# A change to a kernel

A Trainium2 kernel in Tile. Each change is traced through the code before it is run; then its result is given, and at the end why.

## The inputs

From the reference program:

~~~python
D_MODEL = 1024
BATCH = 1
SEQ = 1024
DEPTH = 1
N_BRANCH = 3
MIX_W = D_MODEL // 2
RWKV_HEAD = 64
RWKV_HEADS = MIX_W // RWKV_HEAD
RWKV_DECAY_RANK = 64
RWKV_A_RANK = 64
RWKV_G_RANK = 128
RWKV_GN_EPS = RWKV_HEAD * 1e-5
S5_GROUP = 16
S5_GROUPS = MIX_W // S5_GROUP
S5_STATE = 64
GLA_HEADS = 4
GLA_DV = MIX_W // GLA_HEADS
GLA_DK = GLA_DV // 2
GLA_GATE_RANK = 16
GLA_GATE_NORM = 16.0
GLA_CHUNK = 64
N_MEM = 256
XA_HEADS = 4
XA_HEAD = D_MODEL // XA_HEADS
D_FF = 2816
CONV_W = 3
NORM_EPS = 1e-6
RWKV_SIZES = (MIX_W, MIX_W, MIX_W, RWKV_DECAY_RANK, RWKV_A_RANK, RWKV_G_RANK)
RWKV_COLS = 3 * MIX_W + RWKV_DECAY_RANK + RWKV_A_RANK + RWKV_G_RANK
S5_COLS = MIX_W
GLA_SIZES = (GLA_HEADS * GLA_DK, GLA_HEADS * GLA_DK, MIX_W, GLA_GATE_RANK, MIX_W)
GLA_COLS = 2 * GLA_HEADS * GLA_DK + 2 * MIX_W + GLA_GATE_RANK
GATE_COLS = N_BRANCH * D_MODEL
IN_SIZES = (RWKV_COLS, S5_COLS, GLA_COLS, GATE_COLS)
N_IN = RWKV_COLS + S5_COLS + GLA_COLS + GATE_COLS
~~~

The reference program's inputs, by name, type and shape:

~~~text
x: float32 [1, 1024, 1024]
mem: float32 [1, 256, 1024]
norm_mix: float32 [1, 1024]
w_in: float32 [1, 1024, 6928]
rw_mu: float32 [1, 1792]
rw_w0: float32 [1, 512]
rw_w_up: float32 [1, 64, 512]
rw_a0: float32 [1, 512]
rw_a_up: float32 [1, 64, 512]
rw_g_up: float32 [1, 128, 512]
rw_k_k: float32 [1, 512]
rw_k_a: float32 [1, 512]
rw_r_k: float32 [1, 8, 64]
rw_ln_w: float32 [1, 512]
rw_ln_b: float32 [1, 512]
s5_a_re: float32 [1, 32, 64]
s5_a_im: float32 [1, 32, 64]
s5_b_re: float32 [1, 32, 64, 16]
s5_b_im: float32 [1, 32, 64, 16]
s5_c_re: float32 [1, 32, 16, 64]
s5_c_im: float32 [1, 32, 16, 64]
s5_d: float32 [1, 32, 16]
s5_log_step: float32 [1, 32]
s5_w_glu: float32 [1, 512, 512]
s5_b_glu: float32 [1, 512]
gla_gk_up: float32 [1, 16, 256]
gla_gk_b: float32 [1, 256]
gla_norm: float32 [1, 128]
w_branch: float32 [1, 3, 512, 1024]
w_out: float32 [1, 1024, 1024]
norm_mem: float32 [1024]
norm_xattn: float32 [1, 1024]
xa_wq: float32 [1, 1024, 1024]
xa_wkv: float32 [1, 1024, 2048]
xa_wo: float32 [1, 1024, 1024]
norm_ffn: float32 [1, 1024]
ffn_w_up: float32 [1, 1024, 5632]
ffn_conv: float32 [1, 3, 5632]
ffn_conv_b: float32 [1, 5632]
ffn_w_down: float32 [1, 2816, 1024]
norm_final: float32 [1024]
~~~

## The kernel

This version passes the check below. Parts that the changes do not touch are left out, as marked.

~~~python
import math
from contextlib import ExitStack
import concourse.bass as bass
import concourse.tile as tile
from concourse import mybir
from concourse._compat import with_exitstack
from concourse.masks import make_identity
F32 = mybir.dt.float32
F32R = mybir.dt.float32r
I32 = mybir.dt.int32
AF = mybir.ActivationFunctionType
ALU = mybir.AluOpType
AX = mybir.AxisListType.X
PSUM = bass.MemoryType.PSUM
# ... lines 15 to 32 left out
class Trunk:
    def __init__(self, ctx, tc, A, out):
        self.ctx, self.tc, self.nc, self.A, self.out = ctx, tc, tc.nc, A, out
# ... lines 36 to 41 left out
    def setup(self):
        nc, ctx, A = self.nc, self.ctx, self.A
        self.cp = cp = self.pool(ctx, "const")
# ... lines 45 to 48 left out
        self.ident = cp.tile([128, 128], F32, name="ident")
        make_identity(nc, self.ident)
        self.ones_bd = cp.tile([128, 128], F32, name="ones_bd")
# ... lines 52 to 54 left out
        self.m_strict = cp.tile([128, 64], F32, name="m_strict")
        self.m_incl = cp.tile([128, 64], F32, name="m_incl")
# ... lines 57 to 62 left out
        self.m_bd = cp.tile([128, 128], F32, name="m_bd")
        nc.vector.memset(self.m_bd[:], 0.0)
        for h in range(2):
            s = slice(h * 64, h * 64 + 64)
            nc.vector.tensor_copy(self.m_bd[s, s], self.m_incl[s, :])
        self.m_scan = cp.tile([128, 512], F32, name="m_scan")
        nc.vector.memset(self.m_scan[:], 1.0)
        nc.vector.memset(self.m_scan[:].rearrange("p (c t) -> p c t", t=64)[:, :, 63:64], 0.0)
        self.half_pi = cp.tile([128, 1], F32, name="half_pi")
        nc.vector.memset(self.half_pi[:], math.pi / 2)
    def vectors(self):
        nc, cp, A = self.nc, self.cp, self.A
# ... lines 75 to 78 left out
        self.vc = cp.tile([128, o], F32, name="vc")
        self.cv = cp.tile([128, 176], F32, name="cv")
        nc.sync.dma_start(self.vc[:], A["cols"])
        self.omu = cp.tile([128, 14], F32, name="omu")
        self.omka = cp.tile([128, 4], F32, name="omka")
# ... lines 84 to 114 left out
        hk = [(h, u) for h in range(halves) for u in range(KB // 4)]
        for h, u in hk if by_half else sorted(hk, key=lambda x: x[1]):
            w = us[u]
            for k in range(u * 4, u * 4 + 4):
                self.mm3(ps[:, h * 512:h * 512 + N], w[0][:, k % 4, :], w[1][:, k % 4, :],
                         rhs(k, h, 0), rhs(k, h, 1), k == 0, k == KB - 1)
        return ps
    def fm_pair(self, wap, j, rhs, KB):
        ps = self.psd.tile([128, 1024], F32, tag="d", name="ps_fm")
        for q in range(2):
            c = (j + q) * 128
            us = self.fm_units(wap[:, c:c + 128], KB)
            for k in range(KB):
                w = us[k // 4]
                self.mm3(ps[:, q * 512:q * 512 + 512], w[0][:, k % 4, :], w[1][:, k % 4, :], rhs(k, 0), rhs(k, 1), k == 0, k == KB - 1)
        return ps
    def tm_block(self, wap, lhs, KB, tts, evac, alt=False):
        n = wap.shape[1]
        ku = 512 // n if n <= 256 else 2 if n <= 272 else 1
        us = [self.wunit(wap[u * ku * 128:(u + 1) * ku * 128, :], ku, n) for u in range(KB // ku)]
        for i in range(0, len(tts), 4):
            part = tts[i:i + 4]
            if alt and i:
                o = [self.psm.tile([128, 512], F32, tag="m", name="ps_tm")[:, :n] for _ in part]
            else:
                ps = [self.psd.tile([128, 1024], F32, tag="d", name="ps_tm") for _ in range(-(-len(part) // 2))]
                o = [ps[j // 2][:, (j % 2) * 512:(j % 2) * 512 + n] for j in range(len(part))]
            for u, w in enumerate(us):
                for j, tt in enumerate(part):
                    for k in range(u * ku, u * ku + ku):
                        self.mm3(o[j], lhs(k, tt, 0), lhs(k, tt, 1), w[0][:, k % ku, :], w[1][:, k % ku, :], k == 0, k == KB - 1)
            for j, tt in enumerate(part):
                evac(tt, o[j])
    def new_T(self, pool, name):
        return {(k, l): pool.tile([128, T], F32R, tag=f"b{k}_{l}", name=f"{name}{k}_{l}") for k in range(8) for l in range(2)}
    def rsqrt_small(self, p, x, scale, eps, n, cols, rows=128):
        v = self.nc.vector
        t = lambda nm, dt=F32: p.tile([rows, cols], dt, tag="rs" + nm, name="rs_" + nm, bufs=n)
        xe, y, b, i = t("x"), t("y"), t("b"), t("i", I32)
        v.tensor_scalar(xe[:], x, float(scale), float(eps), op0=ALU.mult, op1=ALU.add)
        v.tensor_scalar(i[:], xe[:].bitcast(I32), 1, None, op0=ALU.logical_shift_right)
        v.tensor_scalar(y[:].bitcast(I32), i[:], -1.0, float(0x5f3759df), op0=ALU.mult, op1=ALU.add)
        for _ in range(3):
            v.tensor_tensor(b[:], y[:], y[:], op=ALU.mult)
            v.scalar_tensor_tensor(b[:], xe[:], -0.5, b[:], op0=ALU.mult, op1=ALU.mult)
            v.scalar_tensor_tensor(y[:], b[:], 1.5, y[:], op0=ALU.add, op1=ALU.mult)
        return y
    def const(self, val):
        if val not in self.consts:
            t = self.cp.tile([128, 1], F32, name=f"c{len(self.consts)}")
            self.nc.vector.memset(t[:], val)
            self.consts[val] = t
        return self.consts[val][:]
    def norm_tile(self, p, xt, rs):
        h = p.tile([128, D], F32, tag="hn", name="hn", bufs=5)
        self.nc.vector.tensor_scalar(h[:], xt, rs, None, op0=ALU.mult)
        return h
    def sumsq(self, p, xt, ss):
        sq = p.tile([128, D], F32, tag="sq", name="sq", bufs=1)
        self.nc.scalar.activation(sq[:], xt, AF.Square, accum_out=ss)
    def to_fm(self, hs, gain, dst, whole=None):
        nc = self.nc
        n = len(hs) * 128
        for k in range(8):
            ps = self.psm.tile([128, 512], F32, tag="m", name="ps_t")
            for i, h in enumerate(hs):
                nc.tensor.transpose(ps[:, i * 128:i * 128 + 128], h[:, k * 128:k * 128 + 128], self.ident[:])
            g = self.v(gain, k)
            nc.scalar.mul(dst(k, 0), ps[:, :n], g)
            nc.vector.scalar_tensor_tensor(dst(k, 1), ps[:, :n], g, dst(k, 0).bitcast(F32), op0=ALU.mult, op1=ALU.subtract)
            if whole:
                nc.scalar.mul(whole(k), ps[:, :n], g)
    def start(self, pool):
        self.hT = self.new_T(pool, "hT")
        with ExitStack() as c2:
            p = self.pool(c2, "nrm")
            def load(src):
                t = p.tile([128, D], F32, tag="xt", name="xt", bufs=8)
                self.nc.sync.dma_start(t[:], src)
                return t
            def scales(xs):
                n = len(xs)
                ss = p.tile([128, 4], F32, tag="ss", name="ss", bufs=2)
                for i, xt in enumerate(xs):
                    self.sumsq(p, xt[:], ss[:, i:i + 1])
                return self.rsqrt_small(p, ss[:, :n], 1 / D, EPS, 3, n)
            def norm(xs, gain, dst):
                rs = scales(xs)
                self.to_fm([self.norm_tile(p, xt[:], rs[:, i:i + 1]) for i, xt in enumerate(xs)], gain, dst)
            raw = [p.tile([128, 2, 256], F32, name=f"memT{u}") for u in range(4)]
            other_vectors = self.vectors()
            us = []
            for u in range(4):
                self.nc.sync.dma_start(raw[u][:], self.A["memT"][u * 256:u * 256 + 256, :].rearrange("(k p) t -> p k t", p=128))
                if u < 2:
                    us.append(self.wunit(self.A["xa_wkv"][0][u * 512:u * 512 + 512, :128], 4, 128))
            self.mT = {(k, l): p.tile([128, 256], F32R, name=f"mT{k}{l}") for k in range(8) for l in range(2)}
            for k in range(8):
                g, t = self.v("nmem", k), raw[k // 2][:, k % 2]
                self.nc.scalar.mul(self.mT[k, 0][:], t, g)
                self.nc.vector.scalar_tensor_tensor(self.mT[k, 1][:], t, g, self.mT[k, 0][:].bitcast(F32), op0=ALU.mult, op1=ALU.subtract)
            self.kvp, self.keys = p, []
            xs = []
            def load_x():
                for _ in range(4):
                    xs.append(load(self.A["x"][0, len(xs) * 128:len(xs) * 128 + 128, :]))
            def norm_half(h):
                norm(xs[h * 4:h * 4 + 4], "nmix", lambda k, l: self.hT[k, l][:, h * 512:h * 512 + 512])
            self.kv_k(0, us)
            load_x()
            self.kv_k(1)
            self.kv_k(2)
            self.kv_k(3)
            load_x()
            norm_half(0)
            self.mrs = scales([load(self.A["mem"][0, tt * 128:tt * 128 + 128, :]) for tt in range(2)])
            self.kv_v(0)
            norm_half(1)
            ones = p.tile([128, 128], F32, name="ones")
            self.nc.gpsimd.memset(ones[:], 1.0)
            mrb = p.tile([128, 256], F32, name="mrb")
            dg = p.tile([128, 256], F32, name="dg")
            for i in range(2):
                self.nc.vector.tensor_scalar(dg[:, i * 128:i * 128 + 128], self.ident[:], self.mrs[:, i:i + 1], None, op0=ALU.mult)
            ps = self.psm.tile([128, 512], F32, tag="m", name="ps_rb")
            self.nc.tensor.matmul(ps[:, :256], ones[:], dg[:], start=True, stop=True)
            self.nc.scalar.copy(mrb[:], ps[:, :256])
            for j, o in enumerate(self.keys):
                self.nc.vector.tensor_tensor(o[:], o[:], mrb[:], op=ALU.mult)
                self.nc.gpsimd.dma_start(self.d_k[j * 128:j * 128 + 128, :], o[:])
            for j in range(1, 4):
                self.kv_v(j)
            other_vectors()
    def h_rhs(self, k, h, l):
        return self.hT[k, l][:, h * 512:h * 512 + 512]
    def h_lhs(self, k, tt, l):
        return self.hT[k, l][:, tt * 128:tt * 128 + 128]
    def cmul(self, p, outr, outi, ar, ai, br, bi, shape, eng=None):
        e = eng or self.nc.vector
        t1 = p.tile([128] + shape, F32, tag="cm1", name="cm1")
        t2 = p.tile([128] + shape, F32, tag="cm2", name="cm2")
        e.tensor_tensor(t1[:], ar, br, op=ALU.mult)
        e.tensor_tensor(t2[:], ai, bi, op=ALU.mult)
        e.tensor_tensor(outr, t1[:], t2[:], op=ALU.subtract)
        t3 = p.tile([128] + shape, F32, tag="cm1", name="cm3")
        t4 = p.tile([128] + shape, F32, tag="cm2", name="cm4")
        e.tensor_tensor(t3[:], ar, bi, op=ALU.mult)
        e.tensor_tensor(t4[:], ai, br, op=ALU.mult)
        e.tensor_tensor(outi, t3[:], t4[:], op=ALU.add)
    def exp_exact(self, p, x, n, name):
        v = self.nc.vector
        xc, k, r, q = (p.tile([128, n], F32, name=f"{name}_{i}") for i in "xkrq")
        v.tensor_scalar(xc[:], x, -87.0, 88.0, op0=ALU.max, op1=ALU.min)
        v.tensor_scalar(k[:], xc[:], 1.0 / math.log(2.0), MAGIC, op0=ALU.mult, op1=ALU.add)
        v.tensor_scalar(k[:], k[:], MAGIC, None, op0=ALU.subtract)
        v.scalar_tensor_tensor(r[:], k[:], -LN2HI, xc[:], op0=ALU.mult, op1=ALU.add)
        v.scalar_tensor_tensor(r[:], k[:], -LN2LO, r[:], op0=ALU.mult, op1=ALU.add)
        v.tensor_scalar(q[:], r[:], 1.0 / 5040, None, op0=ALU.mult)
        for c in (1 / 720, 1 / 120, 1 / 24, 1 / 6, 0.5, 1.0):
            v.scalar_tensor_tensor(q[:], q[:], float(c), r[:], op0=ALU.add, op1=ALU.mult)
        v.tensor_scalar(q[:], q[:], 1.0, None, op0=ALU.add)
        ik = p.tile([128, n], I32, name=f"{name}_i")
        v.tensor_scalar(ik[:], k[:], 127.0, 8388608.0, op0=ALU.add, op1=ALU.mult)
        v.tensor_tensor(q[:], q[:], ik[:].bitcast(F32), op=ALU.mult)
        return q
    def s5(self, c1, pk, fill):
        nc, A, v = self.nc, self.A, self.nc.vector
        self.ys5 = self.dr.tile([MW, T], F32, name="ys5")
        KD = self.dr.tile([32, 16, 240], F32, name="s5_k")
        UD = self.dr.tile([MW, 8, 128], F32, name="s5_u")
        with c1:
            po = self.pool(c1, "s5o")
            YT = [po.tile([128, T], F32, name=f"s5yt{b}") for b in range(4)]
            with ExitStack() as c2:
                p = self.pool(c2, "s5p")
                self.s5_states(p, pk, YT, KD, UD, fill)
                fill(13)
            with ExitStack() as c2:
                p = self.pool(c2, "s5g")
                H = [[p.tile([128, T], F32R, name=f"s5h{b}{l}") for l in range(2)] for b in range(4)]
                for b in range(4):
                    for h in range(2):
                        s = slice(h * 512, h * 512 + 512)
# ... lines 298 to 305 left out
    def s5_states(self, p, pk, YT, KD, UD, fill):
        nc, A, v = self.nc, self.A, self.nc.vector
        ident = self.ident
        ar, ai, lst, dcol = (pk[:, o:o + n] for o, n in ((0, 16), (16, 16), (32, 16), (48, 4)))
        B, C = ([pk[:, o + i * 256:o + i * 256 + 256].rearrange("p (g c) -> p g c", g=16) for i in range(2)] for o in (52, 564))
# ... lines 311 to 327 left out
        sn, cs = f("sn"), f("cs")
        nc.scalar.activation(sn[:], r[:], AF.Sin)
# ... lines 330 to 335 left out
        v.tensor_tensor(pw(1, 1), mag[:], sn[:], op=ALU.mult)
# ... lines 337 to 373 left out
        S = p.tile([128, 2, 8, 129], F32, name="s5s")
        v.memset(S[:, :, :, 0:1], 0.0)
        YG = p.tile([128, 8, 256], F32, name="s5yg")
        for hf in range(2):
# ... lines 378 to 388 left out
            for qd in range(2):
                g0 = hf * 8 + qd * 4
                gs = slice(g0, g0 + 4)
# ... lines 392 to 414 left out
            def kernels(qd):
                g0 = hf * 8 + qd * 4
                gs = slice(g0, g0 + 4)
# ... lines 418 to 447 left out
            gs8 = slice(hf * 8, hf * 8 + 8)
# ... lines 449 to 459 left out
            for d in range(7):
                w = 1 << d
                step(slice(2 * w - 1, 128, 2 * w), slice(w - 1, 128, 2 * w), d)
            for d in range(5, -1, -1):
                w = 1 << d
                n = len(range(3 * w - 1, 128, 2 * w))
                step(slice(3 * w - 1, 128, 2 * w), slice(2 * w - 1, 2 * w - 1 + 2 * w * (n - 1) + 1, 2 * w), d)
# ... lines 467 to 500 left out
    def gla(self):
        nc, A, v = self.nc, self.A, self.nc.vector
        self.ygla = self.dr.tile([MW, T], F32, name="ygla")
        W = A["w_in"][0]
        with ExitStack() as c1:
# ... lines 506 to 538 left out
            for hp in range(2):
# ... lines 540 to 546 left out
                for h in range(2):
# ... lines 548 to 561 left out
                    for j in range(2):
                        s = slice(j * 64, j * 64 + 64)
                        cs = slice(h * 8, h * 8 + 8)
# ... lines 565 to 570 left out
                for c4 in range(4):
                    cs = slice(c4 * 4, c4 * 4 + 4)
# ... lines 573 to 588 left out
                    for i in range(4):
                        c = c4 * 4 + i
                        if c < 15:
                            nc.scalar.mul(Us[:, i, :], ps[:, i * 128:i * 128 + 128], P[:, c + 1:c + 2])
# ... lines 593 to 618 left out
                for c4 in range(4):
                    cs = slice(c4 * 4, c4 * 4 + 4)
# ... lines 621 to 626 left out
                    for h in range(2):
                        ts = slice(c4 * 256, c4 * 256 + 256)
# ... lines 629 to 633 left out
    def mixed(self, blk, out):
        nc = self.nc
        ps = self.fm_block(self.A["w_in"][0][:, blk * 128:blk * 128 + 128], self.h_rhs, 8)
        nc.scalar.mul(out[:], ps[:], self.omu[:, blk:blk + 1])
        nc.vector.scalar_tensor_tensor(out[:, 1:], ps[:, :T - 1], self.v("mu", blk), out[:, 1:], op0=ALU.mult, op1=ALU.add)
    def rw_setup(self, p):
        nc, A = self.nc, self.A
# ... lines 641 to 645 left out
        self.rw_pc = p.tile([128, 4, 2, 16], F32, name="rw_pc")
# ... lines 647 to 653 left out
    def rw1(self, p, after):
        nc, A, v = self.nc, self.A, self.nc.vector
# ... lines 656 to 664 left out
        for i in range(2):
            s, o = slice(i * 64, i * 64 + 64), slice(64 - i * 64, 128 - i * 64)
# ... lines 667 to 671 left out
        def lowrank(i, fs, ts, ps):
            s = slice(i * 64, i * 64 + 64)
# ... lines 674 to 678 left out
        for pr in range(4):
            rkv = []
            fs = slice(pr * 128, pr * 128 + 128)
# ... lines 682 to 685 left out
            for hf in range(2):
                ts = slice(hf * 512, hf * 512 + 512)
# ... lines 688 to 699 left out
                for h in range(2):
                    v.tensor_copy(self.rw_pc[64:128, pr, h, hf * 8:hf * 8 + 8], pc[h * 64:h * 64 + 64, :])
# ... lines 702 to 724 left out
                nc.gpsimd.dma_start(self.d_r[pr * 128:pr * 128 + 128, ts], AR[:, 1, :])
                for i, src in enumerate((AR[:, 0, :], g[:], c[:], vv)):
                    ps = self.psm.tile([128, 512], F32, tag="m", name="ps_tm")
                    for j in range(4):
                        nc.tensor.transpose(ps[:, j * 128:j * 128 + 128], src[:, j * 128:j * 128 + 128], self.ident[:])
                    tm = p.tile([128, 512], F32, tag="tm", name="tm", bufs=3)
                    (nc.scalar.copy if i % 2 else v.tensor_copy)(tm[:], ps[:])
                    nc.gpsimd.dma_start(self.d_tm[i, ts, pr * 128:pr * 128 + 128].rearrange("(t q) f -> q t f", q=128),
                                        tm[:].rearrange("q (t f) -> q t f", t=4))
                for i, src in enumerate((g, c)):
                    for h in range(2):
                        s = slice(h * 64, h * 64 + 64)
                        nc.scalar.copy(BD[i][s, :, s], src[s, :].rearrange("p (c t) -> p c t", t=64))
                    st = p.tile([128, 2, 8, 64], F32, tag="st", name="st", bufs=2)
                    for c4 in range(2):
                        ps = self.psm.tile([128, 512], F32, tag="m", name="ps_g")
                        for j in range(4):
                            ci = c4 * 4 + j
                            nc.tensor.matmul(ps[:, j * 128:j * 128 + 128], BD[i][:, ci, :], AR[:, :, ci * 64:ci * 64 + 64],
                                             start=True, stop=True)
                        pv = ps[:].rearrange("p (c x t) -> p x c t", x=2, t=64)
                        for x, m in enumerate((self.m_strict, self.m_incl)):
                            v.tensor_tensor(st[:, x, c4 * 4:c4 * 4 + 4, :], pv[:, x],
                                            m[:].unsqueeze(1).to_broadcast([128, 4, 64]), op=ALU.mult)
                    for x in range(2):
                        nc.gpsimd.dma_start(self.d_st[2 * i + x, pr, :, ts], st[:, x].rearrange("p c t -> p (c t)"))
                ps = self.psm.tile([128, 512], F32, tag="m", name="ps_b")
                hs = [p.tile([128, 512], F32R, tag=f"r{n}", name=f"ho_{n}") for n in ("sg", "d")]
                self.split(hs[0][:], hs[1][:], ho[:])
                for i in range(2):
                    nc.tensor.matmul(ps[:], ones_r[:], hs[i][:], start=i == 0, stop=i == 1)
                bo = p.tile([128, 512], F32, tag="bo", name="bo", bufs=2)
                v.tensor_tensor(bo[:], ps[:], vv, op=ALU.mult)
                nc.gpsimd.dma_start(self.d_bon[pr * 128:pr * 128 + 128, ts], bo[:])
            after(pr)
    def rw_solve(self, p, pp):
        nc, v = self.nc, self.nc.vector
        Lt = p.tile([128, 32, 32], F32, tag="sl", name="sl")
        X = p.tile([128, 32, 32], F32, tag="sx", name="sx")
        tmp = p.tile([128, 256], F32, tag="stmp", name="stmp")
        for q in range(2):
            for hb in range(4):
                h, bl = divmod(hb, 2)
                src = self.d_st[0, 2 * pp + q, h * 64 + bl * 32:h * 64 + bl * 32 + 32, :].rearrange("s (c b t) -> c s b t", b=2, t=32)
                o = q * 64 + hb * 16
                nc.sync.dma_start(Lt[o:o + 16], src[:, :, bl, :])
        v.memset(X[:], 0.0)
        v.memset(X[:].rearrange("p a b -> p (a b)")[:, ::33], 1.0)
        for m in range(31):
            sh = [128, 31 - m, m + 1]
            t = tmp[:, :sh[1] * sh[2]].rearrange("p (a b) -> p a b", a=sh[1])
            v.tensor_tensor(t, Lt[:, m, m + 1:32].unsqueeze(2).to_broadcast(sh), X[:, m, 0:m + 1].unsqueeze(1).to_broadcast(sh), op=ALU.mult)
            v.tensor_tensor(X[:, m + 1:32, 0:m + 1], X[:, m + 1:32, 0:m + 1], t, op=ALU.add)
        for q in range(2):
            nc.gpsimd.dma_start(self.d_x[2 * pp + q].rearrange("b c t j -> (b c) (t j)"), X[q * 64:q * 64 + 64].rearrange("p t j -> p (t j)"))
    def rw2(self, p, p0, fill):
        nc, A, v = self.nc, self.A, self.nc.vector
        ring = []
        for i in range(2):
            pi = p if i else p0
            t = {n: self.bd_tile(pi, f"w{n}{i}", 8) for n in ("ak", "a", "v")}
            for n in ("n", "x"):
                t[n] = pi.tile([128, 8, 128], F32, name=f"w{n}{i}")
                nc.gpsimd.memset(t[n][:], 0.0)
            t["ri"] = pi.tile([128, 2, 8, 64], F32, name=f"wri{i}")
            for h in range(2):
                s = slice(h * 64, h * 64 + 64)
                nc.gpsimd.tensor_copy(t["ri"][s, 1], self.ident[s, s].unsqueeze(1).to_broadcast([64, 8, 64]))
            ring.append(t)
        S0 = {}
        for pr in range(4):
            for i in range(2):
                S0[pr, i] = p.tile([128, 128], F32, name=f"s0_{pr}_{i}")
                nc.gpsimd.memset(S0[pr, i][:], 0.0)
        f3 = lambda ap: ap.rearrange("p (c t) -> p c t", t=64)
        c3 = lambda ap: ap.rearrange("p (c k) -> p c k", c=4)
        n = 0
        todo, prev = [], []
        def step():
            pr, g, ops = todo.pop(0)
            with self.tc.high_priority(200):
                prev.append((pr, g, self.rw2_steps(p, pr, g, ops, S0)))
        def norm():
            if len(prev) > 1:
                self.rw2_norm(p, *prev.pop(0))
        for hf in range(2):
            for pr in range(4):
                t = ring[n % 2]
                n += 1
                ts = slice(hf * 512, hf * 512 + 512)
                fs = slice(pr * 128, pr * 128 + 128)
                R = [p.tile([128, 2, 8, 64] if i == 0 else [128, 8, 2, 64], F32, tag=f"R{i}", name=f"R{i}", bufs=2) for i in range(2)]
                nc.sync.dma_start(R[0][:, 0], f3(self.d_st[1, pr, :, ts]))
                nc.sync.dma_start(R[1][:, :, 0, :], f3(self.d_st[3, pr, :, ts]))
                nc.sync.dma_start(t["ri"][:, 0], f3(self.d_r[fs, ts]))
                for h in range(2):
                    s = slice(h * 64, h * 64 + 64)
                    hs = slice(pr * 128 + h * 64, pr * 128 + h * 64 + 64)
                    st = lambda i: self.d_tm[i, ts, hs].rearrange("(c s) f -> s c f", s=64)
                    b0, b1 = slice(h * 64, h * 64 + 32), slice(h * 64 + 32, h * 64 + 64)
                    for bl, b in enumerate((b0, b1)):
                        nc.sync.dma_start(t["x"][b, :, b], self.d_x[pr, 2 * h + bl, hf * 8:hf * 8 + 8].rearrange("c t j -> t c j"))
                    nc.sync.dma_start(t["n"][b0, :, b1], f3(self.d_st[0, pr, b0, ts])[:, :, 32:64])
                    nc.sync.dma_start(R[0][s, 1], st(1))
                    nc.sync.dma_start(t["a"][s, :, s], st(0))
                    nc.sync.dma_start(t["ak"][s, :, s], f3(self.d_st[2, pr, s, ts]))
                    nc.sync.dma_start(t["v"][s, :, s], st(3))
                    nc.sync.dma_start(R[1][s, :, 1, :], st(2))
                for g2 in range(2):
                    z, qm = self.rw2_prods(p, g2 * 4, t, R, c3)
                    fill()
                    z()
                    if todo:
                        step()
                    todo.append((pr, hf * 2 + g2, qm()))
                    norm()
                    fill()
        step()
        norm()
        self.rw2_norm(p, *prev.pop(0))
    def rw2_prods(self, p, c0, t, R, c3):
        nc, v = self.nc, self.nc.vector
        x2 = lambda tl, c: tl[:, c0 + c].rearrange("p x t -> p (x t)")
        def prod(name, lhs, rhs):
            ps = self.psm.tile([128, 512], F32, tag="m", name="ps_" + name)
            for c in range(4):
                nc.tensor.matmul(ps[:, c * 128:c * 128 + 128], lhs(c), rhs(c), start=True, stop=True)
            return c3(ps[:])
        tl = lambda nm: p.tile([128, 4, 128], F32, tag="q" + nm, name="q" + nm, bufs=1 if nm == "vl" else 2)
        ps = prod("vl", lambda c: t["n"][:, c0 + c, :], lambda c: t["x"][:, c0 + c, :])
        vl = tl("vl")
        with self.tc.high_priority(100):
            nc.scalar.copy(vl[:], ps)
        ps = prod("w1", lambda c: t["x"][:, c0 + c, :], lambda c: R[0][:, :, c0 + c, :])
        w1 = tl("w1")
        with self.tc.high_priority(100):
            v.tensor_copy(w1[:], ps)
        ps = prod("x1", lambda c: t["ak"][:, c0 + c, :], lambda c: t["v"][:, c0 + c, :])
        x1 = tl("x1")
        nc.scalar.copy(x1[:], ps)
        zs = []
        def second():
            ps = prod("z", lambda c: vl[:, c, :], lambda c: w1[:, c, :])
            z = tl("z")
            zs.append(z)
            with self.tc.high_priority(100):
                v.tensor_tensor(z[:], ps, w1[:], op=ALU.add)
        def third():
            z = zs[0]
            ps = prod("qm", lambda c: t["a"][:, c0 + c, :], lambda c: z[:, c, :])
            qm = tl("qm")
            x4 = lambda a: a.rearrange("p c (x t) -> p c x t", x=2)
            with self.tc.high_priority(100):
                v.tensor_tensor(x4(qm[:]), x4(ps), t["ri"][:, :, c0:c0 + 4].rearrange("p x c t -> p c x t"), op=ALU.add)
            return [(z[:, c, :], x1[:, c, :], x2(R[1], c), t["v"][:, c0 + c, :], qm[:, c, :]) for c in range(4)]
        return second, third
    def rw2_steps(self, p, pr, g, ops, S0):
        nc, v = self.nc, self.nc.vector
        ps = self.psm.tile([128, 512], F32, tag="m", name="ps_p")
        for c in range(4):
            ci = g * 4 + c
            o = ps[:, c * 128:c * 128 + 128]
            z, x1, rk, vv, qm = ops[c]
            nc.tensor.matmul(o, z, x1, start=True, stop=False)
            nc.tensor.matmul(o, rk, vv, start=False, stop=ci == 0)
            if ci:
                nc.tensor.matmul(o, qm, S0[pr, ci % 2][:], start=False, stop=True)
            if ci < 15:
                sn = S0[pr, (ci + 1) % 2]
                v.tensor_scalar(sn[0:64, 0:64], o[64:128, 0:64], self.rw_pc[64:128, pr, 0, ci + 1:ci + 2], None, op0=ALU.mult)
                nc.scalar.mul(sn[64:128, 64:128], o[64:128, 64:128], self.rw_pc[64:128, pr, 1, ci + 1:ci + 2])
        y = p.tile([64, 8, 64], F32, tag="ysb", name="ysb", bufs=2)
        nc.scalar.copy(y[:], ps[0:64, :].rearrange("p (k f) -> p k f", k=8))
        return y
    def rw2_norm(self, p, pr, g, y):
        nc, v = self.nc, self.nc.vector
        ts = slice(g * 256, g * 256 + 256)
        fs = slice(pr * 128, pr * 128 + 128)
        bo = p.tile([128, 256], F32, tag="ybo", name="ybo", bufs=1)
        nc.sync.dma_start(bo[:], self.d_bon[fs, ts])
        m = p.tile([64, 2, 8], F32, tag="ym", name="ym", bufs=2)
        bc = lambda a: a.unsqueeze(2).to_broadcast([64, 8, 64])
        v.tensor_reduce(m[:, 0], y[:], axis=AX, op=ALU.add)
        v.scalar_tensor_tensor(y[:], bc(m[:, 0]), -1.0 / 64, y[:], op0=ALU.mult, op1=ALU.add)
        sq = p.tile([64, 8, 64], F32, tag="ysq", name="ysq", bufs=1)
        nc.scalar.activation(sq[:], y[:], AF.Square)
        v.tensor_reduce(m[:, 1], sq[:], axis=AX, op=ALU.add)
        rs = self.rsqrt_small(p, m[:, 1], 1 / 64, 64e-5, 2, 8, 64)
        v.tensor_tensor(y[:], y[:], bc(rs[:]), op=ALU.mult)
        ps = self.psm.tile([128, 512], F32, tag="m", name="ps_yt")
        for c in range(4):
            nc.tensor.transpose(ps[:, c * 64:c * 64 + 64], y[:, 2 * c:2 * c + 2, :].rearrange("p h f -> p (h f)"), self.ident[0:64, 0:64])
        yf = p.tile([128, 256], F32, tag="yf", name="yf", bufs=2)
        nc.scalar.activation(yf[:], ps[:, 0:256], AF.Identity, bias=self.v("lnb", pr), scale=self.v("lnw", pr))
        v.tensor_tensor(yf[:], yf[:], bo[:], op=ALU.add)
        ps = self.psm.tile([128, 512], F32, tag="m", name="ps_g2")
        nc.tensor.matmul(ps[:, 0:256], self.rw_gup[:, fs], self.rw_g[:, ts], start=True, stop=True)
        v.tensor_tensor(yf[:], yf[:], ps[:, 0:256], op=ALU.mult)
        nc.gpsimd.dma_start(self.yrw[fs, ts], yf[:])
    def gate_w(self, i, j):
        c0 = C_GATE + i * D + j * 128
        return self.A["w_in"][0][:, c0:c0 + 128]
    def gate_block(self, i, j, **kw):
        nc = self.nc
        ps = self.fm_block(self.gate_w(i, j), self.h_rhs, 8, **kw)
        sg = self.st.tile([128, T], F32, tag="st", name="gate", bufs=2)
        nc.scalar.activation(sg[:], ps[:], AF.Sigmoid)
        nc.sync.dma_start(self.d_gate[i, j], sg[:])
    def at(self, n, shape=(512,), dt=F32R):
        return self.ap_.tile([128, *shape], dt, tag=f"a{n}", name=f"a{n}")
    def load_Y(self, src, h, n0):
        Y = {}
        for k in range(4):
            for l in range(2):
                Y[k, l] = self.at(n0 + k * 2 + l)
            raw = self.wp.tile([128, 544], F32, tag="wraw", name="yraw", bufs=self.wraw)
            self.nc.sync.dma_start(raw[:, :512], src[k * 128:k * 128 + 128, h * 512:h * 512 + 512])
            self.split(Y[k, 0][:], Y[k, 1][:], raw[:, :512])
        return Y
    def branch(self, i, j, Y):
        nc, v = self.nc, self.nc.vector
        ps = self.fm_block(self.A["w_branch"][0, i][:, j * 128:j * 128 + 128], lambda k, h, l: Y[h][k, l][:], 4)
        sg = self.st.tile([128, T], F32, tag="st", name="gsg", bufs=2)
        nc.sync.dma_start(sg[:], self.d_gate[i, j])
        for h in range(2):
            s = slice(h * 512, h * 512 + 512)
            if i == 1:
                self.M[j, h] = self.at(j * 2 + h, dt=F32)
                v.tensor_tensor(self.M[j, h][:], sg[:, s], ps[:, s], op=ALU.mult)
            else:
                m = self.M[j, h][:]
                v.tensor_tensor(sg[:, s], sg[:, s], ps[:, s], op=ALU.mult)
                nc.gpsimd.tensor_tensor(m, m, sg[:, s], op=ALU.add)
    def branch0(self, h, j, Y, hi):
        nc, v = self.nc, self.nc.vector
        ps = self.fm_pair(self.A["w_branch"][0, 0], j, lambda k, l: Y[k, l][:], 4)
        sg = self.st.tile([128, 2, 512], F32, tag="st", name="gsg", bufs=2)
        nc.sync.dma_start(sg[:], self.d_gate[0, j:j + 2, :, h * 512:h * 512 + 512].rearrange("j p t -> p j t"))
        v.tensor_tensor(sg[:], sg[:], ps[:].rearrange("p (j t) -> p j t", j=2), op=ALU.mult)
        for q in range(2):
            v.tensor_tensor(sg[:, q], sg[:, q], self.M[j + q, h][:], op=ALU.add)
            t = self.mg[j + q, h] = (hi(j + q), self.at((j + q) * 2 + h))
            self.split(t[0][:], t[1][:], sg[:, q])
# ... lines 968 to 975 left out
    def kv_v(self, j):
        nc = self.nc
        def evac(tt, ps):
            o = self.kvp.tile([128, 256], F32, tag="vo", name="vo", bufs=3)
            nc.scalar.mul(o[:], ps, self.mrs[:, tt:tt + 1])
# ... lines 981 to 983 left out
    def bt(self, k, l, h, dt=F32R):
        return self.bp.tile([128, 512], dt, tag=f"b{k}_{l}_{h}", name=f"b{k}_{l}_{h}")
    def proj(self, wap, src, h, cb):
        v = self.nc.vector
        cs = slice(cb * 512, cb * 512 + 512)
# ... lines 989 to 1000 left out
    def norm_x(self, gain, h, hT, whole=None):
        nc, p = self.nc, self.tp
        for k in range(8):
            for l in range(2):
                hT[k, l, h] = self.bt(k, l, h)
        ss, ts = p.tile([128, 4], F32, tag="ss", name="ss", bufs=2), slice(h * 4, h * 4 + 4)
        nc.vector.tensor_tensor(ss[:], self.ss[:, 0, ts], self.ss[:, 1, ts], op=ALU.add)
        rs = self.rsqrt_small(p, ss[:], 1 / D, EPS, 2, 4)
        for g in range(2):
            hs = [p.tile([128, D], F32, tag="hn", name="hn", bufs=2) for _ in range(2)]
            for i, hn in enumerate(hs):
                nc.vector.tensor_scalar(hn[:], self.x[h * 4 + g * 2 + i][:], rs[:, g * 2 + i:g * 2 + i + 1], None, op0=ALU.mult)
            self.to_fm(hs, gain, lambda k, l: hT[k, l, h][:, g * 256:g * 256 + 256],
                       whole and (lambda k: whole(k)[:, g * 256:g * 256 + 256]))
    def query(self, hT, h, j):
        ps = self.fm_pair(self.A["xa_wq"][0], j, lambda k, l: hT[k, l, h][:], 8)
# ... lines 1017 to 1020 left out
    def attend(self, hd, h):
# ... lines 1022 to 1032 left out
        for i in range(2):
            ps = self.psm.tile([128, 512], F32, tag="m", name="ps_sc")
            o = ps[:].rearrange("p (i k) -> p i k", i=2)
            for i2 in range(2):
                ts = slice((i * 2 + i2) * 128, (i * 2 + i2) * 128 + 128)
                for kb in range(2):
                    s = slice(kb * 256, kb * 256 + 256)
# ... lines 1040 to 1043 left out
            pr = p.tile([128, 2, 256], F32, tag="pr", name="pr", bufs=2)
# ... lines 1045 to 1054 left out
        for db in range(2):
            ps = self.psm.tile([128, 512], F32, tag="m", name="ps_ov")
            for kb in range(2):
                ds = slice(kb * 256 + db * 128, kb * 256 + db * 128 + 128)
# ... lines 1059 to 1062 left out
    def wino_inputs(self, p, h3, raw):
        nc, v = self.nc, self.nc.vector
        B = {}
        for k in range(4):
# ... lines 1067 to 1075 left out
            for i, n in ((2, "n1"), (1, "t2"), (3, "t3"), (0, "t4")):
                hi, lo = B[n, k] = [self.at(i * 8 + k * 2 + l) for l in range(2)]
                if n == "t2":
                    nc.scalar.mul(hi[:], f[n][:], -1.0)
# ... lines 1080 to 1103 left out
    def wino_product(self, ps, w, B, name, first, last):
# ... lines 1105 to 1109 left out
        for k in range(4):
            s = slice(k * 128, k * 128 + 128)
            t = B[name, k]
            nc.tensor.matmul(ps, hi[:, s], t[0][:], start=first and k == 0, stop=False, skip_group_check=True)
            nc.tensor.matmul(ps, hi[:, s], t[1][:], start=False, stop=False, skip_group_check=True)
            nc.tensor.matmul(ps, lo[:, s], t[0][:], start=False, stop=last and k == 3, skip_group_check=True)
    def ffn(self, hT, raw):
        nc, A, v = self.nc, self.A, self.nc.vector
        self.d_act = self.dr.tile([7, NB * 128, 512], F32, name="d_act")
        rhs = lambda k, h, l: hT[k, l, h][:]
# ... lines 1120 to 1126 left out
        def finish(b, cs):
            nc.scalar.activation(cs[0][:], cs[0][:], AF.Silu)
            v.tensor_tensor(cs[0][:], cs[0][:], cs[1][:], op=ALU.mult)
            r = slice(b % NB * 128, b % NB * 128 + 128)
# ... lines 1131 to 1151 left out
        with ExitStack() as c2:
# ... lines 1153 to 1155 left out
            for tap in range(3):
                s = slice(tap * 44 + NFF, tap * 44 + 2 * NFF)
                v.tensor_scalar(cvn[:, s], self.cv[:, s], -1.0, None, op0=ALU.mult)
            B = self.wino_inputs(p, hT, raw)
            half = (slice(0, 512), slice(512, T))
# ... lines 1161 to 1214 left out
    def ffn_down(self):
        nc, A, v = self.nc, self.A, self.nc.vector
# ... lines 1217 to 1220 left out
        of = {n: places[16 + i * NB:16 + i * NB + NB] for i, n in enumerate(("b11", "b12", "b22", "b21"))}
        spare = of["b12"] + of["b22"]
        act_at = {"a11": 0, "s3": 1, "s2": 2, "s4": 3, "s1": 4, "a12": 5, "a22": 6}
        R = {}
        with ExitStack() as c2:
# ... lines 1226 to 1246 left out
            def weight(n, b, t=None):
# ... lines 1248 to 1251 left out
                with self.tc.high_priority(200):
                    if op:
                        v.tensor_tensor(w, R[x, b][:], R[y, b][:], op=op)
                    if n == "t2":
                        nc.scalar.mul(t[0], w, -1.0)
# ... lines 1257 to 1260 left out
            def mm(o, a, w, i, first, last):
                s = slice(i * 128, i * 128 + 128)
                for k, (x, y) in enumerate(((0, 0), (0, 1), (1, 0))):
                    nc.tensor.matmul(o, a[x][:, s], w[y], start=first and k == 0, stop=last and k == 2, skip_group_check=True)
            def add(tt, ch, o, op, done=False):
                s = slice(ch * 512, ch * 512 + 512)
# ... lines 1267 to 1270 left out
            def norm(tts):
                t = slice(tts[0], tts[-1] + 1)
                v.tensor_tensor(ss[:, 0, t], ss[:, 0, t], ss[:, 1, t], op=ALU.add)
                rs = self.rsqrt_small(p, ss[:, 0, t], 1 / D, EPS, 2, len(tts))
                for i, tt in enumerate(tts):
                    for q in range(2):
                        s = slice(q * 512, q * 512 + 512)
                        v.scalar_tensor_tensor(x[tt][:, s], x[tt][:, s], rs[:, i:i + 1], gf[q][:], op0=ALU.mult, op1=ALU.mult)
                        nc.sync.dma_start(self.out[0, tt * 128:tt * 128 + 128, s], x[tt][:, s])
            bank = {"A": [self.psm.tile([128, 512], F32, tag="m", name="ps_dn")[:] for _ in range(4)]}
            def second():
                ps = [self.psd.tile([128, 1024], F32, tag="d", name="ps_dm") for _ in range(2)]
                return [ps[i // 2][:, (i % 2) * 512:(i % 2) * 512 + 512] for i in range(4)]
            def product(an, wn, o, first, last, fetch=()):
                for b in range(NB):
                    for f in fetch:
                        f(b)
                    a, w = act(an, b, ring()), weight(wn, b)
                    for i in range(4):
                        mm(o[i], a, w, i, first and b == 0, last and b == NB - 1)
            product("a11", "b11", bank["A"], True, False, (load_w("b11"), load_w("b12")))
            for tt in range(8):
                x[tt] = self.xt(tt, f"x{tt}")
                nc.gpsimd.dma_start(x[tt][:], self.d_x[tt * 128:tt * 128 + 128, :])
            for q in range(2):
                nc.gpsimd.dma_start(gf[q][:], A["norm_final"][q * 512:q * 512 + 512].partition_broadcast(128))
            for i in range(4):
                add(i, 0, bank["A"][i], ALU.add)
            bank["B"] = second()
            product("s1", "n1", bank["B"], True, False, (load_w("b22"),))
            for i in range(4):
                add(4 + i, 1, bank["B"][i], ALU.subtract)
            product("s2", "t2", bank["A"], False, False)
            for i in range(4):
                add(i, 1, bank["A"][i], ALU.add)
            product("s4", "b22", bank["B"], False, True, (load_w("b21"),))
            for i in range(4):
                add(i, 1, bank["B"][i], ALU.add, True)
            product("s3", "t3", bank["A"], False, False)
            for i in range(4):
                add(4 + i, 1, bank["A"][i], ALU.subtract, True)
            bank["B"] = second()
            product("a12", "b21", bank["B"], True, True)
            for i in range(4):
                add(i, 0, bank["B"][i], ALU.add, True)
            norm((0, 1, 2, 3))
            n, last = NB - len(spare) // 4, []
            for b in range(NB):
                t = [f(F32R) for f in spare[(b - n) * 4:(b - n) * 4 + 4]] if b >= n else None
                a = act("a22", b, t[:2] if t else ring())
                w = weight("t4", b, [y[:] for y in t[2:]] if t else None)
                if t:
                    last.append((b, a, w))
                else:
                    for i in range(4):
                        mm(bank["A"][i], a, w, i, False, False)
            for i in range(4):
                for b, a, w in last:
                    mm(bank["A"][i], a, w, i, False, b == NB - 1)
                add(4 + i, 0, bank["A"][i], ALU.subtract, True)
                if i:
                    norm({1: (4, 5), 2: (6,), 3: (7,)}[i])
    def run(self):
        nc, A = self.nc, self.A
        self.setup()
        self.d_gate = self.dr.tile([3, 8, 128, T], F32, name="d_gate")
        gates = [(i, j) for i in (1, 2, 0) for j in range(8)]
        right, left = ExitStack(), ExitStack()
        self.st = self.pool(right, "st", side="right")
        rwo = self.pool(right, "rwo", side="right")
        self.d_k = self.dr.tile([D, 256], F32, name="d_k")
        self.d_v = self.dr.tile([256, D], F32, name="d_v")
        hT, c1 = self.pool(left, "hT"), ExitStack()
        pk = self.pool(c1, "s5k").tile([128, 1076], F32, name="s5pk")
        nc.sync.dma_start(pk[:], A["s5_par"])
        self.start(hT)
        todo = gates[:13]
        def fill(n):
            for _ in range(min(n, len(todo))):
                self.gate_block(*todo.pop(0))
        self.s5(c1, pk, fill)
        self.gla()
        self.rw_setup(rwo)
        with ExitStack() as c2:
            rws = self.pool(c2, "rws")
            def after(pr):
                if pr == 2:
                    self.rw_solve(rws, 0)
                if pr < 3:
                    self.gate_block(*gates[13 + pr])
            with ExitStack() as c3:
                self.rw1(self.pool(c3, "rw1"), after)
            for g in gates[16:]:
                self.gate_block(*g)
            self.rw_solve(rws, 1)
        left.close()
        self.ap_ = self.pool(self.ctx, "A")
        self.M, self.mg = {}, {}
        Y = {}
        def ly(n, src, h, n0):
            Y[n, h] = self.load_Y(src, h, n0)
        early, late = [], []
        for i, src in ((1, self.ys5), (2, self.ygla)):
            early.append(lambda i=i, src=src: [ly(i, src, h, 16 + h * 8) for h in range(2)])
            early += [lambda i=i, j=j: self.branch(i, j, [Y[i, 0], Y[i, 1]]) for j in range(8)]
        late.append(lambda: ly(0, self.yrw, 0, 16))
        late += [lambda j=j: self.branch0(0, j, Y[0, 0], lambda b: self.at(24 + b)) for j in range(0, 8, 2)]
        rw2 = ExitStack()
        rp = self.pool(rw2, "rw2", side="right")
        early.pop(0)()
        done = [0, 0]
        def fill():
            done[0] += 1
            g = done[0]
            upto = -(-len(early) * g // 26) if g <= 26 else len(early) + -(-len(late) * (g - 26) // 6)
            for f in (early + late)[done[1]:upto]:
                f()
            done[1] = upto
        self.rw2(rp, self.pool(rw2, "rw2_0", side="right"), fill)
        rw2.close()
        xp = [self.pool(self.ctx, "x0"), self.pool(self.ctx, "x1")]
        self.xp = xp
        self.ss = xp[1].tile([128, 2, 8], F32, name="ssx")
        self.x = [self.xt(tt, f"x{tt}") for tt in range(8)]
        for tt in range(8):
            nc.sync.dma_start(self.x[tt][:], A["x"][0, tt * 128:tt * 128 + 128, :])
        self.bp = self.pool(self.ctx, "B")
        for cb in range(2):
            self.proj(A["w_out"][0], self.mg, 0, cb)
        ly(0, self.yrw, 1, 16)
        for j in range(0, 8, 2):
            self.branch0(1, j, Y[0, 1], lambda b: self.bt(b, 0, 1))
        right.close()
        mid = ExitStack()
        self.tp = self.pool(mid, "tmp")
        hT, self.q, self.o = {}, {}, {}
        self.norm_x("nxa", 0, hT)
        for cb in range(2):
            self.proj(A["w_out"][0], self.mg, 1, cb)
        self.norm_x("nxa", 1, hT)
        for j in range(0, 8, 2):
            self.query(hT, 0, j)
        for j in range(0, 8, 2):
            with self.tc.high_priority(60):
                self.attend(j // 2, 0)
            self.query(hT, 1, j)
        for j in range(4):
            with self.tc.high_priority(60):
# ... lines 1419 to 1449 left out
def kernel(**inputs):
# ... lines 1451 to 1454 left out
    arrays, A = {}, {}
    columns = lambda a: np.asarray(a).reshape(-1, 128).T
# ... lines 1457 to 1461 left out
    laid["s5_par"] = np.concatenate([by_state(x) for x in (s5["a_re"], s5["a_im"], np.repeat(s5["log_step"], 64))] + [columns(s5["d"])]
# ... lines 1463 to 1465 left out
    for name, a in laid.items():
        a = np.ascontiguousarray(a)
        arrays[f"in_{name}"] = a
        A[name] = nc.dram_tensor(f"in_{name}", a.shape, mybir.dt.from_np(a.dtype), kind="ExternalInput").ap()
# ... lines 1470 to 1474 left out
~~~

## The check

Each version is built for the chip and then run in the instruction-level simulator with its race detector on. The run must end, and the outputs must be finite and agree with the reference within bounds. A version can fail by a data race, a semaphore race, a deadlock, NaN or inf, wrong values, a read of memory that it has not written, or a refusal by the build. The simulator fills memory that was never written with NaN and refuses most reads of bytes that still belong to an earlier tile. Tile gives a tile its slot at its first write; tiles of one tag take their slots in the order in which the code first writes them, while other ready work may be reordered; a deadlock over slots is found when the kernel is built.

## Change 1, to the kernel above

~~~diff
--- before.py
+++ after.py
@@ -794,8 +794,7 @@
         S0 = {}
         for pr in range(4):
             for i in range(2):
-                S0[pr, i] = p.tile([128, 128], F32, name=f"s0_{pr}_{i}")
-                nc.gpsimd.memset(S0[pr, i][:], 0.0)
+                S0[pr, i] = [p.tile([128, 64], F32, name=f"s{h}_{pr}_{i}") for h in range(2)]
         f3 = lambda ap: ap.rearrange("p (c t) -> p c t", t=64)
         c3 = lambda ap: ap.rearrange("p (c k) -> p c k", c=4)
         n = 0
@@ -888,11 +887,13 @@
             nc.tensor.matmul(o, z, x1, start=True, stop=False)
             nc.tensor.matmul(o, rk, vv, start=False, stop=ci == 0)
             if ci:
-                nc.tensor.matmul(o, qm, S0[pr, ci % 2][:], start=False, stop=True)
+                for h in range(2):
+                    s = slice(h * 64, h * 64 + 64)
+                    nc.tensor.matmul(o[:, s], qm[s], S0[pr, ci % 2][h][s], start=False, stop=True, skip_group_check=True)
             if ci < 15:
                 sn = S0[pr, (ci + 1) % 2]
-                v.tensor_scalar(sn[0:64, 0:64], o[64:128, 0:64], self.rw_pc[64:128, pr, 0, ci + 1:ci + 2], None, op0=ALU.mult)
-                nc.scalar.mul(sn[64:128, 64:128], o[64:128, 64:128], self.rw_pc[64:128, pr, 1, ci + 1:ci + 2])
+                v.tensor_scalar(sn[0][0:64], o[64:128, 0:64], self.rw_pc[64:128, pr, 0, ci + 1:ci + 2], None, op0=ALU.mult)
+                nc.scalar.mul(sn[1][64:128], o[64:128, 64:128], self.rw_pc[64:128, pr, 1, ci + 1:ci + 2])
         y = p.tile([64, 8, 64], F32, tag="ysb", name="ysb", bufs=2)
         nc.scalar.copy(y[:], ps[0:64, :].rearrange("p (k f) -> p k f", k=8))
         return y
~~~

### Trace

1. The hunks.
 - `rw2`: each `S0[pr, i]` changes from one zeroed [128,128] tile to a list of two [128,64] tiles named `s{h}_{pr}_{i}`. The gpsimd memset goes.
 - `rw2_steps`, state product: one K=128, N=128 matmul becomes two K=64, N=64 matmuls on partitions `s` and columns `s` of the same `o`, in the "m" PSUM tile `ps`, with `skip_group_check=True`.
 - `rw2_steps`, state update: DVE writes `sn[0][0:64]` and ACT writes `sn[1][64:128]`. Their sources are unchanged.

2. Space and names. Eight tiles of 512 bytes per partition become sixteen of 256, so both totals are 4096 bytes. h, pr and i give 16 distinct names. Nothing grows.

3. With the memset gone, is an unwritten half read? At ci=0 `if ci:` is false, so no state is read. Then `sn = S0[pr, 1]`, and `sn[0][0:64]` and `sn[1][64:128]` are written. At ci=1 the reads are `S0[pr, 1][0][0:64]` and `S0[pr, 1][1][64:128]`, exactly those bytes. At ci=8, index 0 is read, written at ci=7. At ci=15, index 1 is read, written at ci=14, and `if ci < 15` stops further writes. The other 64 partitions of each tile are never touched. No NaN arises here.

4. Is the algebra the same? The old state was zero off its two diagonal 64x64 blocks. Columns 0:64 of `o` therefore received only `qm[0:64].T @ state[0:64, 0:64]`, and columns 64:128 only the lower product. The new pair computes just these. `qm` arrives as `qm[:, c, :]`, so `qm[s]` is [64,128], the state slice is [64,64] and the output is [128,64]. Shapes fit.

5. Accumulation bits. For each c, `z, x1` with `start=True` clears the bits of the bank's written quadrants and sets them on its 128 columns. `rk, vv` adds. Both new matmuls have `start=False` and land on columns whose bits are set, so both add. The next c's start clears bits of finished columns only, whose data stays. The halves stop separately under `skip_group_check`, and the Trainium skill's PSUM page says `last_mm` has no effect on hardware. Values hold if the writes land.

6. Operand legality. At h=0 both operands start at partition 0; at h=1 both start at 64, an allowed row position for K=64. The output starts at partition 0 and fills 128 partitions. The DVE and ACT operands keep their partition starts (source 64, destination 0 or 64), with one PSUM tensor input each. No refusal is visible.

7. State reuse. At ci=2, `sn` is index 1, which the ci=1 matmuls read. Tile tracks that write-after-read on each tile, and the PSUM reads by DVE and ACT depend on PE's writes to the bank. Those cross-engine pairs carry semaphores.

8. Are the two new PE writes ordered with each other? Take c=1, ci=1. The h=0 matmul contracts partitions 0:64, hence row groups 0-1 of the array. The h=1 matmul contracts 64:128, hence row groups 2-3. Both write all 128 partitions of the one 2 KiB bank of `ps`: columns 128:192 and 192:256. They are thus two row tiles of one mode, in the same bank and the same four quadrants. The Trainium skill's PSUM page says that different row tiles cannot access the same bank at once, that software must synchronise them, and that disjoint columns do not help.

9. Does a line close that? Both are on the tensor queue, consecutive, with no instruction of another engine between them that depends on h=0. The h=0 matmul needs DVE's `sn[0]`; the h=1 matmul needs ACT's `sn[1]`. Those waits concern earlier work at ci=0 and do not wait for the h=0 matmul to finish. Tile leaves two TensorE instructions in queue order only, and this does not suffice across row tiles. The skill's TensorE page has matmuls on different row groups run concurrently, starting about 4 ns apart. In-order starts and ends do not prevent overlap. Before the change K=128 used all rows, so this pair did not exist. The conflict stands.

10. How often: every c with ci nonzero. At g=0 it occurs for c=1..3, and at g=1..3 for all four c, in each of four pairs. ci=15 runs the pair too. The K=128 products beside them span all rows; whether they also count against a 64-row tile is not needed for the finding.

11. Forecast. Values, initialisation, space and slots trace clean. The one fault is the pair of row-tiled matmuls into one bank with nothing ordering them, present from the first ci=1. The race detector should report it as a PSUM bank conflict before any value is compared.

Verdict before the run: it fails with a data race (chance of passing: 17 in 100).

### Result

The version failed with a data race.

~~~text
PsumBankConflict: PSUM bank conflict (core 0): PE WRITE(ps_p_8063) and the earlier PE WRITE(ps_p_8063) both use PSUM bank 5, partitions 0-31, and nothing orders them: the earlier instruction is PE instruction #4164 and engine PE is only synchronized with PE instructions through #4158. PSUM collision: two Tensor Engine matmuls from different row tiles (stationary operands at SBUF partitions 0 and 64, tiling mode 64x128) write the same PSUM bank quadrant (partitions 0-127 and 0-127) without ordering. The PE array runs different row tiles of one tiling mode concurrently; on trn2 this is NRT error 1004 (PSUM_COLLISION) at 4 or more fp32 columns per matmul and silently wrong sums at 1-2 columns.
Prior Instruction I-8070 :  PE Matmult out=[dt.float32@ps_p_8063_set+128:[[512, 128], [1, 64]]] in=[dt.float32@s0_0_1_7891_set:[[64, 64], [1, 64]], dt.float32@qqm_7996_set+128:[[512, 64], [1, 128]]] start_tensor_calc=False stop_tensor_calc=True tile_size=(64, 128) tile_position=(0, 0) 
Current Instruction I-8071 :  PE Matmult out=[dt.float32@ps_p_8063_set+192:[[512, 128], [1, 64]]] in=[dt.float32@s1_0_1_7892_set+4096:[[64, 64], [1, 64]], dt.float32@qqm_7996_set+32896:[[512, 64], [1, 128]]] start_tensor_calc=False stop_tensor_calc=True tile_size=(64, 128) tile_position=(64, 0)  update:S[PE_49]+=4
~~~

## Trying a fix

Step 8 found it: I-8070 (`s0_0_1`, `tile_position=(0, 0)`) and I-8071 (`s1_0_1`, `(64, 0)`) write `ps_p_8063` at offsets 128 and 192 in bank 5. Each row tile needs its own PSUM tile; full-row products would bring back the memsets.

~~~diff
--- before.py
+++ after.py
@@ -880,21 +880,22 @@
     def rw2_steps(self, p, pr, g, ops, S0):
         nc, v = self.nc, self.nc.vector
-        ps = self.psm.tile([128, 512], F32, tag="m", name="ps_p")
+        ps = [self.psm.tile([128, 512], F32, tag="m", name=f"ps_p{h}") for h in range(2)]
         for c in range(4):
             ci = g * 4 + c
-            o = ps[:, c * 128:c * 128 + 128]
+            o = [ps[h][:, c * 64:c * 64 + 64] for h in range(2)]
             z, x1, rk, vv, qm = ops[c]
-            nc.tensor.matmul(o, z, x1, start=True, stop=False)
-            nc.tensor.matmul(o, rk, vv, start=False, stop=ci == 0)
-            if ci:
-                for h in range(2):
-                    s = slice(h * 64, h * 64 + 64)
-                    nc.tensor.matmul(o[:, s], qm[s], S0[pr, ci % 2][h][s], start=False, stop=True, skip_group_check=True)
+            for h in range(2):
+                s = slice(h * 64, h * 64 + 64)
+                nc.tensor.matmul(o[h], z, x1[:, s], start=True, stop=False)
+                nc.tensor.matmul(o[h], rk, vv[:, s], start=False, stop=ci == 0)
+                if ci:
+                    nc.tensor.matmul(o[h], qm[s], S0[pr, ci % 2][h][s], start=False, stop=True, skip_group_check=True)
             if ci < 15:
                 sn = S0[pr, (ci + 1) % 2]
-                v.tensor_scalar(sn[0][0:64], o[64:128, 0:64], self.rw_pc[64:128, pr, 0, ci + 1:ci + 2], None, op0=ALU.mult)
-                nc.scalar.mul(sn[1][64:128], o[64:128, 64:128], self.rw_pc[64:128, pr, 1, ci + 1:ci + 2])
+                v.tensor_scalar(sn[0][0:64], o[0][64:128, :], self.rw_pc[64:128, pr, 0, ci + 1:ci + 2], None, op0=ALU.mult)
+                nc.scalar.mul(sn[1][64:128], o[1][64:128, :], self.rw_pc[64:128, pr, 1, ci + 1:ci + 2])
         y = p.tile([64, 8, 64], F32, tag="ysb", name="ysb", bufs=2)
-        nc.scalar.copy(y[:], ps[0:64, :].rearrange("p (k f) -> p k f", k=8))
+        for h in range(2):
+            nc.scalar.copy(y[:, h::2, :], ps[h][0:64, 0:256].rearrange("p (c f) -> p c f", c=4))
         return y
     def rw2_norm(self, p, pr, g, y):
~~~

Each `ps_p` bank now sees 64-row tiles from one start partition only, so the reported pair is gone. The split copies preserve the c, h order of `y`. Two "m" slots are held instead of one; `ffn_down` already holds four, and every wait points to earlier code, so deadlock is unlikely. The remaining risk is a conflict between full-row and 64-row matmuls in one bank, which this first fault may have hidden. Chance of passing: 86 in 100.

The patched version stopped with an error in the simulator.

~~~text
RuntimeError: Attempt to read from psum tensor ps_p0_8063 but that data is in the middle of an accumulation group. 
~~~

### A second try, on top of the first

The bank conflict is not reported now; a second fault of change 1 shows, which the first patch left in. The message refuses a read of `ps_p0_8063`, the h=0 bank, as still inside an accumulation group. From ci=1 on, `z, x1` opens a group with `start=True` under the group check, `rk, vv` has `stop=ci == 0`, hence False, and the only `stop=True` is on the `qm[s]` product. That product carries `skip_group_check=True`, so its stop likely goes uncounted, and the DVE read of `o[0][64:128, :]` meets an open group. At ci=0 `rk, vv` closes the group itself. In `mm` and `wino_product` every product carries the flag, so none mixes. The repair must let the last product close its group. All three now write the same 64 columns, so the exemption has no purpose; extending it would loosen the check.

~~~diff
--- before.py
+++ after.py
@@ -890,5 +890,5 @@
                 nc.tensor.matmul(o[h], rk, vv[:, s], start=False, stop=ci == 0)
                 if ci:
-                    nc.tensor.matmul(o[h], qm[s], S0[pr, ci % 2][h][s], start=False, stop=True, skip_group_check=True)
+                    nc.tensor.matmul(o[h], qm[s], S0[pr, ci % 2][h][s], start=False, stop=True)
             if ci < 15:
                 sn = S0[pr, (ci + 1) % 2]
~~~

Start, middle and stop now name the same partitions and columns under one check, and each bank's group closes before its next one opens, so the DVE and ACT reads should find it closed. Space and instruction counts stay the same. What remains is a group check that objects to a 64-row product ending a full-row group, or a conflict between the two modes; neither is indicated by a printed line. Chance of passing: 85 in 100.

The patched version passed the check.

The run confirms that each row tile with its own bank, and each group with a counted stop, passes; the patched version was not run on a chip. The first try's bank split removes the collision that a chip would meet. The second try changes only what the simulator's group check counts: `last_mm` has no effect on hardware, so a chip would not have met the open group. Together they keep the split states and the 64-row products without memsets. It gives up one more "m" slot, issues `z, x1` and `rk, vv` twice at 64 columns, and copies `y` in two parts. No run tested the flag's removal without the bank split. No other printed place needs mending.

## Why change 1 failed

The rule stands in the Trainium skill's PSUM page: different row tiles of one tiling mode may not write one bank and quadrant at once, disjoint columns included. Before the change the 128-row product used every row group, so queue order was enough. A chip would be harmed: at 64 fp32 columns, above the measured threshold of 4, the page gives error 1004. This kernel on a chip: not run.

The second rule is the simulator's: a group opened by a checked matmul has to be closed by a checked one before its bytes are read.

The trace in hindsight. Steps 8 and 9 decided the first fault: two row tiles, one bank, and no wait on the first half's completion. Recounted: sixteen tiles of 256 bytes make 4096; with ci=g*4+c the pair occurs for c=1..3 at g=0 and for all four c later. Step 3 holds: each 64-row half that is read was written one ci earlier.

Step 5 is right that `last_mm` has no effect on hardware, but it did not ask how the simulator counts a stop under `skip_group_check`. Step 11's "The one fault" was therefore too narrow: the first try kept those flags and met the open group. In the failing version the race likely hid it. Step 10 leaves the neighbouring K=128 products open; in the patched version they share each bank with 64-row products and the check passes.

To carry over. For the simulator, check too that a product which ends an accumulation group is under the same group check as the one that opened it.
